# A change to a kernel

A Trainium2 kernel in raw Bass. Each change is traced through the code before it is run; then its result is given, and at the end why.

## The inputs

From the reference program:

~~~python
D_MODEL = 1024
BATCH = 1
SEQ = 256
DEPTH = 4
GRID_W = 64
CTX_LEN = 256
N_MIXERS = 3
N_A = (DEPTH + 2) // 3
N_B = (DEPTH + 1) // 3
N_C = DEPTH // 3
D_FF = 2816
FFN_CONV = 3
A_HEADS = 16
A_KV_HEADS = 4
A_HEAD_DIM = 64
A_WINDOW = 128
A_BLOCK = 128
ROPE_BASE = 10000.0
B_HEADS = 8
B_HEAD_DIM = 128
B_CONV = 3
B_CHUNK = 64
C_HEADS = 4
C_KEY_DIM = 128
C_VAL_DIM = 256
C_GATE_RANK = 16
C_GATE_TAU = 16.0
C_CHUNK = 64
NORM_EPS = 1e-5
DN_ALPHA = (2 * DEPTH) ** 0.25
DN_BETA = (8 * DEPTH) ** -0.25
kernel_name = 'hybrid_interleaved_swa_gdn_gla_prefix_dit'
~~~

The reference program's inputs, by name, type and shape:

~~~text
x: float32 [1, 256, 1024]
c: float32 [1, 1024]
ctx: float32 [1, 256, 1024]
c_ctx: float32 [1024]
ada_w: float32 [4, 1024, 6144]
ada_b: float32 [4, 6144]
ln_g: float32 [4, 2, 1024]
ln_b: float32 [4, 2, 1024]
ffn_w_up: float32 [4, 1024, 5632]
ffn_conv_w: float32 [4, 3, 2816]
ffn_conv_b: float32 [4, 2816]
ffn_w_down: float32 [4, 2816, 1024]
attn_w_qkv: float32 [2, 1024, 1536]
attn_sink: float32 [2, 16]
attn_w_o: float32 [2, 1024, 1024]
gdn_w_in: float32 [1, 1024, 4128]
gdn_conv_w: float32 [1, 3, 3072]
gdn_a_log: float32 [1, 2, 8]
gdn_dt_bias: float32 [1, 2, 8]
gdn_norm_w: float32 [1, 128]
gdn_w_o: float32 [1, 1024, 1024]
gla_w_in: float32 [1, 1024, 3104]
gla_w_gate2: float32 [1, 2, 16, 512]
gla_gate_b: float32 [1, 2, 512]
gla_norm_w: float32 [1, 256]
gla_w_o: float32 [1, 1024, 1024]
~~~

## The kernel

This version passes the check below. Parts that the changes do not touch are left out, as marked.

~~~python
from contextlib import ExitStack, contextmanager
import numpy as np
import concourse.bass as bass
from concourse import mybir
ALU = mybir.AluOpType
ACT = mybir.ActivationFunctionType
AX = mybir.AxisListType
F32 = mybir.dt.float32
F32R = mybir.dt.float32r
U8 = mybir.dt.uint8
P = 128
D = 1024
# ... lines 13 to 103 left out
class Engine:
    def __init__(self, eng, own, gate):
        self.eng, self.own, self.gate = eng, own, gate
# ... lines 107 to 110 left out
    def next(self, sem, n=1):
        self.skip(sem, n)
        v = self.at[sem.name]
        return v if self.turn is None else v + self.turn[0] * self.turn[1][sem.name]
# ... lines 115 to 117 left out
    def count(self):
        return self.next(self.own, 0)
    def stand(self):
        if self.turn is not None:
            self.eng.sem_inc(self.gate, 1)
# ... lines 123 to 125 left out
        before = dict(self.at)
# ... lines 127 to 134 left out
def build(nc, a, out):
    with ExitStack() as ctx:
# ... lines 137 to 312 left out
        z_done = sem("block_inverses_ready")
# ... lines 314 to 378 left out
        own = {e: sem(f"{e}_step") for e in ("sp", "act", "pe", "dve", "pool")}
# ... lines 380 to 640 left out
        def _(eng):
# ... lines 642 to 654 left out
                    for s in seqs(l):
                        eng.activation(u32[:, t % 2, half(s)], x[:, t, half(s)], ACT.Identity,
                                                bias=aff[:, l_aff, 2 * w + 1, t, s:s + 1],
                                                scale=aff[:, l_aff, 2 * w, t, s:s + 1]).then_inc(act.own, act.step())
                    eng.wait_ge(act.own, act.count())
                    eng.activation(u_hi[:, t, S], u32[:, t % 2, S], ACT.Copy).then_inc(uhi_ready, 1)
                    if ada_layer is not None and t in (0, 4, 5):
                        eng.wait_ge(ada_done, act.next(ada_done))
                        load_ada(ada_layer, 1 if t == 0 else t - 4, ADA_N if t == 0 else 2 * ADA_N)
            first_u = [0]
            def upper(s, first=3):
                for q, n in ((2, first), (3, 1)):
                    eng.wait_ge(w_done, act.next(w_done, n))
                    act.stand()
                    if q == 2:
                        eng.wait_ge(w_loaded[s], act.next(w_loaded[s], 16))
                        act.stand()
                    eng.activation(w_hi[:, q, :], w_raw[:, s, q * PIECE:(q + 1) * PIECE], ACT.Copy).then_inc(w_round, 1)
            def attention(l):
                slot, T = l // 3, toks(l)
                qts = range(T.start // P, TT)
                Q = unit_of_up - 10
                if last(l):
                    for n in range(Q + 1):
                        act.skip(w_loaded[n % 2], 16)
                for n in range(5):
                    if last(l) and n < 3:
                        upper((Q + n + 1) % 2)
                    else:
                        eng.wait_ge(w_done, act.next(w_done, 4))
                    for m in range(2):
                        b = bank[(n % 2) * 2 + m]
                        dst, S = (aq[:, 2 * n + m, T], T) if n < 4 else (ak[:, m, :], slice(0, TOK))
                        eng.activation(dst, b[:, S], ACT.Copy).then_inc(q_copied, 1)
                act.skip(w_done, 4)
                eng.wait_ge(rope_done, act.next(rope_done, 10))
                for gi in range(A_KV):
                    for r in (0, 64):
                        ins = eng.activation(akd[r:r + 64, gi, :], ak[64 * (gi % 2):64 * (gi % 2) + 64, gi // 2, :], ACT.Copy)
                        if (gi, r) == (A_KV - 1, 64):
                            ins.then_inc(kd_ready, 1)
                pairs = [(t, qt) for t in range(KT) for qt in qts]
                keys = lambda qt: TT if qt >= 2 else 2
                pv0 = act.next(pv_done, 0)
                for i in range(len(pairs) + 4):
                    if 0 <= i - 2 < len(pairs):
                        j = i - 2
                        NK = keys(pairs[j][1]) * P
                        if j >= 3:
                            eng.wait_ge(pv_done, pv0 + (j - 3) // 2 + 1)
                        for m in range(2):
                            eng.wait_ge(pt_ready, act.next(pt_ready))
                            eng.activation(apt[:, j % 3, m, 0:NK], bank[4 + m][:, 0:NK], ACT.Copy).then_inc(pts_ready, 1)
                    if i < len(pairs):
                        NK = keys(pairs[i][1]) * P
                        es = ast[:, 2, i % 4, :]
                        eng.wait_ge(nm_ready, act.next(nm_ready))
                        eng.activation(es, es, ACT.Exp).then_inc(act.own, act.step())
                        for m in range(2):
                            ins = eng.activation(ap_[:, i % 3, m, 0:NK], bank[2 * (i % 2) + m][:, 0:NK], ACT.Exp, scale=A_SCALE,
                                                 bias=ast[:, 1, i % 4, m:m + 1], accum_out=ast[:, 3, i % 4, m:m + 1])
                        ins.then_inc(exp_done, 1)
                    if i >= 5 and i % 2 == 1:
                        e = (i - 5) // 2
                        t, q = pairs[2 * e]
                        eng.wait_ge(pv_done, pv0 + e + 1)
                        eng.activation(u_hi[:, t, q * P:(q + 2) * P], bank[6][:, 0:256], ACT.Copy).then_inc(oh_ready, 1)
                act.skip(pv_done, len(pairs) // 2)
            def tail_hi():
                eng.wait_ge(tail_loaded, act.next(tail_loaded, 16))
                eng.activation(tw_hi[:], tw[:], ACT.Copy).then_inc(tail_h, 1)
            def delta_net():
                tail_hi()
                for p in range(17):
                    if p < 16:
                        eng.wait_ge(w_done, act.next(w_done, 4))
                    if p < 16 and not 8 <= p < 12:
                        if p in (5, 6, 7, 12):
                            eng.wait_ge(hv_ready, act.next(hv_ready, 2))
                        for m in range(2):
# ... lines 735 to 741 stand in the diff
                            eng.wait_ge(conv_done, act.next(conv_done))
                            ins = eng.activation((bq, bk, bo)[j // 8][:, j % 8, :], bc[:, m, :], ACT.Silu)
                            if j < 16:
                                ins.then_inc(act.own, act.step())
                            else:
                                ins.then_inc(hv_ready, 1)
                    if 8 <= p < 12:
                        for m in range(2):
                            eng.activation(bg[:, 2 * (p - 8) + m, :], bank[(p % 2) * 2 + m][:], ACT.Silu).then_inc(gate_done, 1)
                    if 1 <= p <= 4 or p >= 13:
                        eng.wait_ge(ss_ready, act.next(ss_ready))
                        eng.activation(srow[:], bank[4][:, 0:P], ACT.Sqrt, bias=con[:, K_COL + 1:K_COL + 2]).then_inc(rt_ready, 1)
                    if p < 4 or 12 <= p < 16:
                        eng.wait_ge(act.own, act.count())
                        for m in range(2):
                            j = 2 * PROJ[p] + m
                            eng.activation(bsq[:, m, :], (bq, bk)[j // 8][:, j % 8, :], ACT.Square).then_inc(sq_h, 1)
                    if p == 1:
                        eng.wait_ge(sm_a, act.next(sm_a))
                        eng.activation(b_e[:], b_ax[:], ACT.Exp, scale=-1.0).then_inc(act.own, act.step())
                        eng.activation(gdp[:, 0, :], gdp[:, 0, :], ACT.Exp).then_inc(act.own, act.step())
                        eng.wait_ge(act.own, act.count())
                        eng.activation(b_ln[:], b_e[:], ACT.Ln, bias=1.0).then_inc(act.own, act.step())
                        eng.activation(b_beta[:], b_beta[:], ACT.Sigmoid).then_inc(sm_b, 1)
                    if p == 4:
                        eng.wait_ge(sm_a, act.next(sm_a, 2))
                        eng.activation(b_negc[:], b_ngc[:], ACT.Exp, scale=-1.0).then_inc(act.own, act.step())
                        eng.activation(b_kd[:], b_kd[:], ACT.Exp).then_inc(act.own, act.step())
                        eng.activation(b_egl[:], bank[6][:, 64:128].rearrange("p (t h) -> p t h", t=TT), ACT.Exp).then_inc(sm_b, 1)
                    if p == 5:
                        for d in range(2):
                            eng.wait_ge(zd_ready, act.next(zd_ready))
                            eng.activation(zN[d][:, 0:1024], zN[d][:, 0:1024], ACT.Exp).then_inc(ze_ready, 1)
                    if p == 6:
                        eng.wait_ge(kk32_ready, act.next(kk32_ready))
                        for m in range(2):
                            eng.activation(kkc[:, :, 16 * m:16 * m + 16].rearrange("p c t -> p t c"),
                                           bank[4 + m][:].rearrange("p (t c) -> p t c", c=32), ACT.Copy).then_inc(kkc_ready, 1)
                eng.wait_ge(sm_a, 6)
                eng.wait_ge(st_zero, act.next(st_zero))
                for s in range(TT):
                    for hg in range(2):
                        first = (s, hg) == (0, 0)
                        for d in range(2):
                            TTm = bt[d][4]
                            th = 8 * (s if d == 0 else s ^ 1) + 4 * hg
                            if first:
                                eng.wait_ge(zt_ready, act.next(zt_ready))
                            else:
                                eng.wait_ge(ty_ready, act.next(ty_ready))
                            for g in range(4):
                                R = slice(32 * g, 32 * g + 32)
                                turn = lambda t: t[R, :, th:th + 4].rearrange("p c t -> p t c")
                                ins = eng.activation(TTm[R, :, R], turn(bTT32[d]), ACT.Copy)
                                if g // 2 == d:
                                    ins = eng.activation(bT[R, :, R], turn(bT32[d]), ACT.Copy)
                            ins.then_inc(diag_ready, 1)
                        for d in range(2):
                            Dm, E = bt[d][0:2]
                            if (s, hg) == (TT - 1, 1):
                                eng.wait_ge(od_ready, 14)
                            elif not first:
                                eng.wait_ge(s_done, act.next(s_done))
                            eng.wait_ge(dm_ready, act.next(dm_ready))
                            eng.activation(Dm[:], Dm[:], ACT.Exp).then_inc(dt_ready, 1)
                            eng.activation(E[:].rearrange("p a b -> p (a b)"), bank[3 * d][:], ACT.Exp).then_inc(e_ready, 1)
                        for d in range(2):
                            Am = bt[d][5]
                            eng.wait_ge(a_ready, act.next(a_ready))
                            for q in range(2):
                                S, T = slice(64 * q + 32 * d, 64 * q + 32 * d + 32), slice(64 * q + 32 - 32 * d, 64 * q + 64 - 32 * d)
                                ins = eng.activation(Am[T, :, S], quad(bank[3 * d][T, :])[:, :, S], ACT.Copy)
                            ins.then_inc(am_ready, 1)
                        for d in range(2):
                            Am = bt[d][5]
                            S, T = slice(64 * d, 64 * d + 64), slice(64 - 64 * d, 128 - 64 * d)
                            eng.wait_ge(a_ready, act.next(a_ready))
                            eng.activation(Am[T, :, S], quad(bank[3 * d][T, :])[:, :, S], ACT.Copy).then_inc(am_ready, 1)
                eng.wait_ge(ty_ready, act.next(ty_ready, 2))
                eng.wait_ge(bo_ready, 16)
# ... lines 822 to 1030 left out
        def _(eng):
# ... lines 1032 to 1051 left out
            def tile_unit(hi, lo, banks, T, between, shared):
                for m in range(2):
# ... lines 1054 to 1063 left out
                    if m == 1:
                        eng.wait_ge(tile_done, pe.next(tile_done, 2))
                        eng.sem_inc(w_done, 4)
# ... lines 1067 to 1152 left out
            def head_finish(heads):
# ... lines 1154 to 1160 left out
                eng.sem_inc(ss_ready, 1)
# ... lines 1162 to 1524 left out
            for l in range(LAYERS):
# ... lines 1526 to 1656 left out
                eng.sem_inc(w_done, 4)
# ... lines 1658 to 1668 left out
        def _(eng):
# ... lines 1670 to 1673 left out
            def modulation(l, parts=range(6), add=True, by_block=False):
# ... lines 1675 to 1703 left out
                eng.sem_inc(mod_ready, 1)
            def modulation_first(h):
# ... lines 1706 to 1712 left out
                eng.sem_inc(mod_ready if h else mod_first, 1)
# ... lines 1714 to 1847 left out
            def z_level(d, stage):
                N, U = (t[d][:, 0:1024].rearrange("p (i j) -> p i j", j=32) for t in (zN, zT))
                a, b = (slice(0, 16), slice(16, 32)) if d == 0 else (slice(16, 32), slice(0, 16))
                if stage == 0:
                    eng.wait_ge(dve.own, dve.count())
                    eng.tensor_copy(N[:, b, b], U[:, b, b].rearrange("p j i -> p i j")).then_inc(dve.own, dve.step())
                for i in range(0, 16, 4):
                    if stage == 0:
                        z_product(N[:, a, b], N[:, b, a], U[:, a, a], i)
                    else:
                        z_product(U[:, a, b], N[:, b, b], N[:, a, b], i)
# ... lines 1859 to 1892 left out
                    for d in range(2):
                        z_row(d, i if d == 0 else 15 - i)
                    for d in range(2):
                        z_sum(d, i if d == 0 else 15 - i)
            def small_columns(part):
                raw = bank[6][:, 0:128].rearrange("p (t n) -> p t n", t=TT)
                v4 = lambda t: t.rearrange("p (t h) -> p t h", t=TT)
                if part == 0:
                    eng.wait_ge(tail_done, dve.next(tail_done))
                    eng.tensor_copy(btz[:], bank[7][0:B_TAIL, :]).then_inc(tz_ready, 1)
                if part == 1:
                    eng.wait_ge(raw_ready, dve.next(raw_ready))
                    dt = gdp[:, 1, :].unsqueeze(1).to_broadcast([P, TT, H2])
                    eng.tensor_tensor(b_x[:], raw[:, :, H2:], dt, ALU.add).then_inc(dve.own, dve.step())
                    eng.tensor_copy(b_beta[:], raw[:, :, 0:H2]).then_inc(dve.own, dve.step())
                    eng.wait_ge(dve.own, dve.count())
                    eng.scalar_tensor_tensor(b_ax[:], b_x[:], -1.0, b_x[:], ALU.mult, ALU.max).then_inc(sm_a, 1)
                if part == 2:
                    eng.wait_ge(sm_b, dve.next(sm_b))
                    eng.scalar_tensor_tensor(b_g[:], b_x[:], 0.0, b_ln[:], ALU.max, ALU.add).then_inc(dve.own, dve.step())
                    eng.wait_ge(dve.own, dve.count())
                    ea = gdp[:, 0, :].unsqueeze(1).to_broadcast([P, TT, H2])
                    eng.tensor_tensor(b_g[:], b_g[:], ea, ALU.mult).then_inc(dve.own, dve.step())
                    eng.wait_ge(dve.own, dve.count())
                    eng.tensor_scalar(b_g[:], b_g[:], -1.0, None, ALU.mult).then_inc(sm_a, 1)
                    eng.tensor_scalar(b_nbeta[:], b_beta[:], -1.0, None, ALU.mult).then_inc(dve.own, dve.step())
                if part == 3:
                    eng.wait_ge(gc_ready, dve.next(gc_ready))
                    eng.tensor_scalar(b_ngc[:], v4(bank[6][:, 0:64]), -1.0, None, ALU.mult).then_inc(dve.own, dve.step())
                    eng.wait_ge(dve.own, dve.count())
                    eng.tensor_tensor(b_kd[:], v4(bank[6][:, 64:128]), b_ngc[:], ALU.add).then_inc(sm_a, 1)
                if part == 4:
                    eng.wait_ge(sm_b, dve.next(sm_b))
                    eng.tensor_scalar(b_negc[:], b_negc[:], -1.0, None, ALU.mult).then_inc(sm_a, 3)
                    dve.skip(sm_a, 6)
            def root_inverted():
                eng.wait_ge(rt_ready, dve.next(rt_ready))
                eng.reciprocal(srow[:], srow[:]).then_inc(hf_ready, 1)
            def heads_scaled(p):
                for m in range(2):
                    j = 2 * PROJ[p] + m
                    h = (bq, bk)[j // 8][:, j % 8, :]
                    eng.wait_ge(hw_ready, dve.next(hw_ready))
                    eng.scalar_tensor_tensor(h, h, B_HD ** -0.5 if j < 8 else 1.0, bank[5 + 2 * m][:], ALU.mult, ALU.mult).then_inc(hn_ready, 1)
            def values_copied(n):
                for m in range(2):
                    eng.wait_ge(tr_ready, dve.next(tr_ready))
                    eng.tensor_copy(bv[:, :, 2 * n + m, :], bank[6 + m][:].rearrange("p (t n) -> p t n", t=TT)).then_inc(tr_used, 1)
            def delta_net():
                tail_low()
                for p in range(18):
                    if p < 16 and not 8 <= p < 12:
                        for m in range(2):
                            j = 2 * PROJ[p] + m
                            eng.wait_ge(conv_c, dve.next(conv_c))
                            conv(bc[:, m, :], bank[(p % 2) * 2 + m][:], vec[:, GDNCW(0) + j:GDNCW(0) + j + 1],
                                 vec[:, GDNCW(2) + j:GDNCW(2) + j + 1], (0, 1))
                    if 1 <= p <= 4 or 13 <= p <= 16:
                        root_inverted()
                    if 2 <= p <= 5 or p >= 14:
                        heads_scaled(p - 2)
                    if p <= 2:
                        small_columns(p)
                    if p in (4, 5):
                        small_columns(p - 1)
                    if p == 5:
                        z_decays()
                    if p == 6:
                        z_weights()
                        values_copied(0)
                        z_factors()
                        z_rows(1, 8)
                    if p == 7:
                        values_copied(1)
                        z_rows(8, 12)
                    if p == 8:
                        z_rows(12, 16)
                    if p == 9:
                        values_copied(2)
                        z_level(0, 0)
# ... lines 1973 to 1981 stand in the diff
                        eng.transpose(flat(bT32[0]), zT[0][:, 0:1024]).then_inc(z_done, 1)
# ... lines 1983 to 1989 stand in the diff
                dve.skip(w_done, 64)
                for s in range(TT):
                    for hg in range(2):
                        hs = slice(hg * 4, hg * 4 + 4)
                        tls = (s, s ^ 1)
                        C = lambda b: slice(b * P, (b + 1) * P)
                        col = lambda d, b: d * B_HEADS + hg * 4 + b
                        four = lambda t, d: t[:, tls[d], col(d, 0):col(d, 0) + 4].unsqueeze(2).to_broadcast([P, 4, P])
                        for d in range(2):
                            Dm = bt[d][0]
                            eng.wait_ge(gb_ready, dve.next(gb_ready))
                            for b in range(4):
                                c = col(d, b)
                                ins = eng.tensor_scalar(Dm[:, b, :], bank[3 * d][:, C(b)], b_ngc[:, tls[d], c:c + 1], 0.0, ALU.add, ALU.min)
                            ins.then_inc(dm_ready, 1)
                        for d in range(2):
                            Dm, NLm = bt[d][0], bt[d][3]
                            eng.wait_ge(dt_ready, dve.next(dt_ready))
                            eng.wait_ge(kk_ready, dve.next(kk_ready))
                            for b in range(4):
                                c = col(d, b)
                                ins = eng.scalar_tensor_tensor(NLm[:, b, :], Dm[:, b, :], b_nbeta[:, tls[d], c:c + 1],
                                                               bank[3 * d + 1][:, C(b)], ALU.mult, ALU.mult)
                            ins.then_inc(nl_ready, 1)
                        for d in range(2):
                            AT = bt[d][2]
                            eng.wait_ge(pat_ready, dve.next(pat_ready))
                            eng.wait_ge(kq_ready, dve.next(kq_ready))
                            eng.tensor_tensor(AT[:], AT[:], quad(bank[3 * d + 2][:]), ALU.mult).then_inc(at_ready, 1)
                        for d in range(2):
                            TTm = bt[d][4]
                            eng.wait_ge(b_ready, dve.next(b_ready))
                            i, o = slice(96 * d, 96 * d + 32), slice(32 + 32 * d, 64 + 32 * d)
                            eng.tensor_copy(bT[o, :, i], quad(bank[3 * d + 1][o, :])[:, :, i])
                            for q in range(2):
                                i, o = slice(64 * q + 32 * d, 64 * q + 32 * d + 32), slice(64 * q + 32 - 32 * d, 64 * q + 64 - 32 * d)
                                ins = eng.tensor_copy(TTm[i, :, o], quad(bank[3 * d + 2][i, :])[:, :, o])
                            ins.then_inc(t_ready, 1)
                        for d in range(2):
                            Dm = bt[d][0]
                            eng.wait_ge(ks_ready, dve.next(ks_ready))
                            if d == 0:
                                eng.wait_ge(nl_ready, dve.next(nl_ready, 2))
                            for b in range(4):
                                c = col(d, b)
                                ins = eng.scalar_tensor_tensor(Dm[:, b, :], bank[6 + d][:, C(b)], b_negc[:, tls[d], c:c + 1],
                                                               bv[:, tls[d], hg * 4 + b, :], ALU.mult, ALU.add)
                            ins.then_inc(y_ready, 1)
                        for d in range(2):
                            TTm = bt[d][4]
                            i, o = slice(64 * d, 64 * d + 64), slice(64 - 64 * d, 128 - 64 * d)
                            eng.wait_ge(b_ready, dve.next(b_ready))
                            eng.tensor_copy(TTm[i, :, o], quad(bank[3 * d + 2][i, :])[:, :, o]).then_inc(t_ready, 1)
                        for d in range(2 if s < TT - 1 else 0):
                            eng.wait_ge(tr_ready, dve.next(tr_ready))
                            eng.tensor_tensor(bt[d][3][:], quad(bank[3 * d + 1][:]), four(b_kd, d), ALU.mult).then_inc(kdm_ready, 1)
                        for d in range(2):
                            eng.wait_ge(ty_ready, dve.next(ty_ready))
                            eng.tensor_tensor(bt[d][5][:], quad(bank[3 * d][:]), four(b_beta, d), ALU.mult).then_inc(vn_ready, 1)
                        for d in range(2):
                            dst = bo[:, hs, tls[d] * P:(tls[d] + 1) * P]
                            eng.wait_ge(od_ready, dve.next(od_ready))
                            if s % 2 == 0:
                                eng.tensor_copy(dst, quad(bank[6 + d][:])).then_inc(bo_ready, 1)
                            else:
                                eng.tensor_tensor(dst, dst, quad(bank[6 + d][:]), ALU.add).then_inc(bo_ready, 1)
                            if s == TT - 1:
                                continue
                            eng.wait_ge(s_done, dve.next(s_done))
                            for b in range(4):
                                c = col(d, b)
                                ins = eng.scalar_tensor_tensor(bS[:, d, hg * 4 + b, :], bS[:, d, hg * 4 + b, :], b_egl[:, tls[d], c:c + 1],
                                                               bank[3 * d + 2][:, C(b)], ALU.mult, ALU.add)
                            ins.then_inc(st_upd, 1)
                        dve.skip(t_ready, 4)
                eng.wait_ge(bo_ready, dve.next(bo_ready, 16))
                dve.skip(st_upd, 13)
            def linear_attention():
                eng.memset(cw2[:], 0.0).then_inc(dve.own, dve.step())
                eng.memset(clow[32:33, :], 1.0).then_inc(w2_zero, 1)
# ... lines 2070 to 2233 left out
            eng.sem_inc(g_done, 2)
# ... lines 2235 to 2245 left out
            eng.sem_inc(xh_ready, KT)
# ... lines 2247 to 2410 left out
~~~

## The check

Each version is built for the chip and then run in the instruction-level simulator with its race detector on. The run must end, and the outputs must be finite and agree with the reference within bounds. A version can fail by a data race, a semaphore race, a deadlock, NaN or inf, wrong values, a read of memory that it has not written, or a refusal by the build. The simulator fills memory that was never written with NaN and refuses most reads of bytes that still belong to an earlier tile. The race detector takes semaphore waits and drains, with what follows from them, as order. Queue order serves between TensorE's matmuls and transposes, except in the row-tile case below; on another engine it does not order a compute instruction's write after an earlier compute instruction's read, whatever the distance. It also counts as data races, when nothing orders them, two engines on one PSUM bank and 32-partition quadrant, reads included; two matmuls from different row tiles of one tiling mode into one bank and quadrant; and two Pool instructions in which different Q7 cores both read or both write the same 16 partitions, the cores being counted from each operand's start partition. A wait on an engine's compute instruction covers its earlier compute instructions. Most reads of SBUF or PSUM bytes last written under another tensor's name are refused, padding included.

## Change 1, to the kernel above

~~~diff
--- before.py
+++ after.py
@@ -735,7 +735,7 @@
                             j = 2 * PROJ[p] + m
                             eng.activation(bc[:, m, :], bank[(p % 2) * 2 + m][:], ACT.Identity,
                                            scale=vec[:, GDNCW(1) + j:GDNCW(1) + j + 1]).then_inc(conv_c, 1)
-                        if p == 13:
+                        if p in (13, 14):
                             eng.wait_ge(z_done, act.next(z_done))
                         for m in range(2):
                             j = 2 * PROJ[p] + m
@@ -1973,9 +1973,12 @@
                         z_level(1, 0)
                     if p == 11:
                         values_copied(3)
+                    if p == 13:
+                        z_level(1, 1)
+                        eng.wait_ge(dve.own, dve.count())
+                        eng.sem_inc(z_done, 1)
+                    if p == 12:
                         z_level(0, 1)
-                    if p == 12:
-                        z_level(1, 1)
                         flat = lambda t: t[:].rearrange("p a b -> p (a b)")
                         turned = lambda d: zT[d][:, 0:1024].rearrange("p (k i) -> p i k", k=32)
                         eng.wait_ge(dve.own, dve.count())
@@ -1983,7 +1986,7 @@
                     if p == 15:
                         eng.transpose(bTT32[0][:], turned(0)).then_inc(dve.own, dve.step())
                         eng.wait_ge(dve.own, dve.count())
-                        eng.wait_ge(z_done, dve.next(z_done))
+                        eng.wait_ge(z_done, dve.next(z_done, 2))
                         eng.transpose(flat(bT32[1]), zT[1][:, 0:1024]).then_inc(zt_ready, 1)
                         eng.transpose(bTT32[1][:], turned(1)).then_inc(zt_ready, 1)
                 eng.memset(bS[:], 0.0).then_inc(st_upd, 1)
~~~

### Trace

1. The hunks in order.
 - ACT `delta_net`: `if p == 13:` becomes `if p in (13, 14):`, a second `eng.wait_ge(z_done, act.next(z_done))` ahead of the Silus of p = 14.
 - DVE `delta_net`: `z_level(0, 1)` moves from p = 11 to p = 12. `z_level(1, 1)` moves from p = 12 to p = 13, followed by an own-step wait and `eng.sem_inc(z_done, 1)`. Buffers: zN, zT and whatever `z_product` uses.
 - DVE p = 15: the wait takes `dve.next(z_done, 2)` instead of one.
 No shape, bank or allocation changes.

2. Does the textual order, with `p == 13` above `p == 12`, break names or sequence? At p = 12 only the second block runs: `z_level(0, 1)`, the lambdas `flat` and `turned`, the own wait, then `eng.transpose(flat(bT32[0]), zT[0][:, 0:1024]).then_inc(z_done, 1)`. At p = 13 only the first runs and uses neither lambda. At p = 15 both names exist. This closes.

3. Counts of `z_done`. Increments: 1 from the transpose at p = 12, 1 from `sem_inc` at p = 13; total 2. ACT waits for 1 at p = 13 and 2 at p = 14. DVE waits for 2 at p = 15. B layers: N_B = (4 + 1) // 3 = 1, so `delta_net` is met once and no later turn inherits a wrong base. The counts agree.

4. Could the wait for 1 be met by the `sem_inc` before the transpose lands? A sequencer increment does not itself await earlier engine work, as the Trainium skill's PSUM page warns for a trailing nop. Here `eng.wait_ge(dve.own, dve.count())` precedes it, after `z_level(1, 1)`. The same form, after that same call, guarded the old transpose. If the level's last product steps `dve.own`, the wait covers it and the earlier transpose. `z_product` is left out, so that step rests on the old use of the counter. The two increments are then ordered, and no semaphore race appears.

5. Is there a cycle? At p = 13 DVE issues its convs, then `root_inverted()`, which waits on `rt_ready`. ACT reaches that Sqrt after `z_done` >= 1 (DVE p = 12) and `conv_done`, whose convs are already issued. DVE then runs `z_level(1, 1)`. At p = 14 ACT emits its two `conv_c` activations before it waits for `z_done` >= 2, which depends on nothing ACT does after its p = 13 Sqrt. DVE at p = 14 gets its `conv_c` first. At p = 15 the DVE wait for 2 is on increments it issued earlier. No cycle among these lines.

6. Data of the levels. `z_level(0, 1)` reads `N[:, b, b]` and `N[:, a, b]` of d = 0, made at p = 9 and before; it writes `U[:, a, b]` of zT[0]. The transpose at p = 12 reads zT[0] after the own wait. `z_level(1, 1)` writes zT[1], first read at p = 15 after `z_done` >= 2, which follows the own wait at p = 13. The transpose that reads zT[0] and the level that writes zT[1] touch different tensors. RAW order closes.

7. Why does ACT wait on `z_done` at all? Its Silus write `(bq, bk, bo)[j // 8]`, which suggests that dead z storage is reused. Allocations and `PROJ` are left out. Could p = 12 Silus overwrite zN[0], now read at p = 12? The old code let p = 12 Silus run beside `z_level(1, 1)`, so zN[1] and the product scratch are clear of them. For zN[0], the old p = 12 conv followed `z_level(0, 1)`, so old order does not exclude an overlap. At p = 13 the wait covers level (0, 1); at p = 14 it covers level (1, 1). The staging fits zN[0] released to p = 13 and zN[1] to p = 14, but no printed line proves it.

8. The transpose into bT32[0] now precedes `z_level(1, 1)`. If bT32[0] lay over zN[1], the level would read foreign bytes. The layout is left out. The waits at p = 15 suggest that bT32[1] follows both zT[0] readers, and these waits remain, with `z_done` >= 2 covering more than before.

9. Weighing. Counts, cycle and direct dependences close. The riskiest access is the Silu write of p = 12 or 13 beside the later z reads. An overlay of zN[0] with the p = 12 heads would show first as a data race. No printed line establishes such an overlay, so a pass is forecast with moderate confidence.

Verdict before the run: it passes the check (chance of passing: 62 in 100).

### Result

The version passed the check.

## Why change 1 passed

A near version deadlocked:

~~~text
DeadlockException: Deadlock detected!
simulate(): machine quiescent with 55 timeline(s) still parked — deadlock:
  core 0 I-1280: parked on SemWait { wait: SyncWait { sync_type: semaphore, id: 109, ant_name: Some("piece_multiplied"), wait_mode: sem_ge_imm, wait_value: Some(236), wait_reg: None }, receive_overhead_ns: 35 }
  core 0 I-17817: parked on SemWait { wait: SyncWait { sync_type: semaphore, id: 155, ant_name: Some("head_roots_ready"), wait_mode: sem_ge_imm, wait_value: Some(5), wait_reg: None }, receive_overhead_ns: 7 }
[cut]
~~~

From that version to this one:

~~~diff
--- before.py
+++ after.py
@@ -736,5 +736,5 @@
                             eng.activation(bc[:, m, :], bank[(p % 2) * 2 + m][:], ACT.Identity,
                                            scale=vec[:, GDNCW(1) + j:GDNCW(1) + j + 1]).then_inc(conv_c, 1)
-                        if p == 13:
+                        if p in (13, 14):
                             eng.wait_ge(z_done, act.next(z_done))
                         for m in range(2):
@@ -1974,8 +1974,10 @@
                     if p == 11:
                         values_copied(3)
+                    if p == 13:
+                        z_level(1, 1)
+                        eng.wait_ge(dve.own, dve.count())
+                        eng.sem_inc(z_done, 1)
                     if p == 12:
                         z_level(0, 1)
-                    if p == 13:
-                        z_level(1, 1)
                         flat = lambda t: t[:].rearrange("p a b -> p (a b)")
                         turned = lambda d: zT[d][:, 0:1024].rearrange("p (k i) -> p i k", k=32)
@@ -1985,5 +1987,5 @@
                         eng.transpose(bTT32[0][:], turned(0)).then_inc(dve.own, dve.step())
                         eng.wait_ge(dve.own, dve.count())
-                        eng.wait_ge(z_done, dve.next(z_done))
+                        eng.wait_ge(z_done, dve.next(z_done, 2))
                         eng.transpose(flat(bT32[1]), zT[1][:, 0:1024]).then_inc(zt_ready, 1)
                         eng.transpose(bTT32[1][:], turned(1)).then_inc(zt_ready, 1)
~~~

The easiest place to break it is the handshake around `root_inverted()` at p = 13. There ACT waits for `z_done` before its Silus, and its `Sqrt`, which increments `rt_ready`, comes after them. DVE at p = 13 waits for `rt_ready` before it reaches the z block. So the `z_done` that ACT needs at p = 13 must come from a block that DVE reaches earlier.

Here it does. `eng.transpose(flat(bT32[0]), zT[0][:, 0:1024]).then_inc(z_done, 1)` stands under p = 12, where `root_inverted()` is not called. The p = 13 `sem_inc` supplies the second count, which ACT wants only at p = 14, after its p = 13 `Sqrt`.

The near version had that transpose under p = 13, so ACT's only `z_done` wait and DVE's `rt_ready` wait faced each other. Its message shows `head_roots_ready` parked at 5: four roots come from p = 1 to 4, and p = 13 asks for the fifth. That this name is `rt_ready` is likely, since its allocation is not printed. ACT's wait on `z_done` would be listed as `block_inverses_ready`, the name in the kernel; it is not among the lines shown and likely lies in the cut part. The other parked wait shown, `piece_multiplied`, is likely a consequence. The rule, a wait must not depend on work queued behind it, follows from the code's order; the message agrees.

The trace in hindsight. The forecast was right. Step 5 decided it: it put DVE's `rt_ready` wait at p = 13 behind ACT's `Sqrt`, and that behind a `z_done` already issued at p = 12. Step 3 recounts to two increments, ACT waits for 1 and 2, and 5 // 3 = 1 layer. Step 9 ranks an overlay of buffers as the riskiest access, though the place most easily broken was the cycle closed in step 5. Steps 4, 7 and 8 rest on left-out lines: `z_product`, the allocations and `PROJ`. The pass settles their doubts for the simulator: no race from the Silus of p = 12 or 13, and no fault from the earlier write of `bT32[0]`. On a chip this is not run.

To carry over. When work that signals another engine moves to a later trip of a loop, list the waits its own engine meets before it in that trip, and check that none needs an instruction the other engine has queued behind its wait for that signal.
